# Four-head graph attention over 50000 edges, with normalised neighbour sums

A Trainium2 kernel in Tile, and a series of changes to it. Each change is traced through the code, then its result is given.

Edges are sorted by source run and destination with min/max networks on VectorE, and ScalarE sign counts locate each block's window of edges. The main loop `run` walks `ND` = 33 blocks of `BD` = 125 destinations: one-hot matmuls gather features into `psx` tiles, ScalarE takes the exponential, VectorE forms `val`, and TensorE sums into the one-bank tile `acc`, with values in columns 0:250 and denominators in 250:254. `Finish.take` copies `acc` to a half of `aT`; `project` multiplies by `Wbd` into `pf`; `invert` and `give` divide and store two blocks at a time, block 32 alone. The framework derives the waits between engines from tile accesses, and a tile's slot is reused only after its readers. A conditional fallback with the sink `Total` covers windows that are too small.

## The reference

~~~python
import numpy as np
def setup_inputs():
    num_nodes, in_features, out_features = 4096, 64, 64
    num_edges = 50000
    n_heads = 4
    return {
        "x": np.random.randn(num_nodes, in_features).astype(np.float32),
        "edge_index": np.random.randint(0, num_nodes, (2, num_edges)).astype(np.int32),
        "weight": np.random.randn(n_heads, in_features, out_features).astype(np.float32) * 0.02,
        "att_src": np.random.randn(n_heads, out_features).astype(np.float32) * 0.02,
        "att_dst": np.random.randn(n_heads, out_features).astype(np.float32) * 0.02,
    }
def reference(x: np.ndarray, edge_index: np.ndarray, weight: np.ndarray,
              att_src: np.ndarray, att_dst: np.ndarray) -> np.ndarray:
    num_nodes, in_features = x.shape
    n_heads, _, out_features = weight.shape
    x_proj = np.zeros((n_heads, num_nodes, out_features), dtype=np.float32)
    for h in range(n_heads):
        x_proj[h] = x @ weight[h]
    src_nodes = edge_index[0]
    dst_nodes = edge_index[1]
    num_edges = len(src_nodes)
    edge_scores = np.zeros((n_heads, num_edges), dtype=np.float32)
    for h in range(n_heads):
        src_att = np.sum(x_proj[h, src_nodes] * att_src[h], axis=-1)
        dst_att = np.sum(x_proj[h, dst_nodes] * att_dst[h], axis=-1)
        edge_scores[h] = src_att + dst_att
    edge_scores = np.where(edge_scores > 0, edge_scores, 0.2 * edge_scores)
    output = np.zeros((n_heads, num_nodes, out_features), dtype=np.float32)
    for h in range(n_heads):
        for i in range(num_edges):
            dst = dst_nodes[i]
            src = src_nodes[i]
            output[h, dst] += np.exp(edge_scores[h, i]) * x_proj[h, src]
    for h in range(n_heads):
        for dst in range(num_nodes):
            edges_to_dst = np.where(dst_nodes == dst)[0]
            if len(edges_to_dst) > 0:
                total = np.sum(np.exp(edge_scores[h, edges_to_dst]))
                output[h, dst] /= (total + 1e-8)
    return output.transpose(1, 0, 2).reshape(num_nodes, -1).astype(np.float32)
import numpy as _np_drawn
_drawn = setup_inputs
def setup_inputs():
    _np_drawn.random.seed(189195722)
    return _drawn()
~~~

## The kernel

This version passes the check below.

~~~python
import dataclasses
from contextlib import ExitStack
import numpy as np
import concourse.bass as bass
import concourse.tile as tile
from concourse import mybir
from concourse._compat import with_exitstack
from concourse.masks import make_identity
P = 128
ALPHA = 0.2
F32 = mybir.dt.float32
BF16 = mybir.dt.bfloat16
I32 = mybir.dt.int32
OP = mybir.AluOpType
ACTF = mybir.ActivationFunctionType
AX = mybir.AxisListType.X
PSUM = bass.MemoryType.PSUM
L = 512
RUN = 8
NR = P // RUN
RL = RUN * L
W1 = 256
W2 = 128
BD = 125
KPAD = float(1 << 24)
def av(a, off, *dims):
    return dataclasses.replace(a, offset=a.offset + off, ap=[list(a.ap[0])] + [list(d) for d in dims])
@with_exitstack
def kernel_body(ctx: ExitStack, tc: tile.TileContext, x: bass.AP, edge_index: bass.AP,
                         weight: bass.AP, att_src: bass.AP, att_dst: bass.AP, out: bass.AP):
    nc = tc.nc
    V, S, G, T = nc.vector, nc.scalar, nc.gpsimd, nc.tensor
    N, Din = x.shape
    H, _, Dout = weight.shape
    E = edge_index.shape[1]
    NB = N // P
    ND = -(-N // BD)
    NI = -(-ND // 8)
    SG = N // NR
    C = H * Dout
    CW = C + H
    XC = Din + 2 * H
    assert (N, Din, H, Dout) == (4096, 64, 4, 64)
    E0, rem = divmod(E, P)
    EL = E0 + (rem > 0)
    assert EL <= L
    t64 = edge_index.tensor
    ei = dataclasses.replace(t64, shape=[t64.shape[0], t64.shape[1], 2], dtype=I32).ap()
    skey1 = nc.dram_tensor("gat_sorted1", (1, P * L + W1), F32).ap()
    skey2 = nc.dram_tensor("gat_sorted2", (1, P * L + W2), I32).ap()
    bin_dram = nc.dram_tensor("gat_bins", (8 * NI, 2, NR, W2), BF16).ap()
    cst = ctx.enter_context(tc.tile_pool(name="cst", bufs=1))
    order = ExitStack()
    order.enter_context(tc.manual_schedule())
    eS = cst.tile([P, EL, 2], I32)
    eD = cst.tile([P, EL, 2], I32)
    EH = EL // 2
    for e in (slice(0, EH), slice(EH, E0)):
        for t, k, eng in ((eS, 0, nc.sync), (eD, 1, nc.scalar)):
            eng.dma_start(out=t[:, e, :], in_=ei[k, 0:P * E0, :].rearrange("(p e) c -> p e c", p=P)[:, e, :])
    if rem:
        r0 = rem // 32 * 32
        V.memset(eS[r0:P, E0, :], N)
        V.memset(eD[r0:P, E0, :], 0)
        for t, k, eng in ((eS, 0, nc.sync), (eD, 1, nc.scalar)):
            eng.dma_start(out=t[0:rem, E0, :], in_=ei[k, P * E0:E, :])
    pidx = cst.tile([P, 1], I32)
    G.iota(pidx[:], pattern=[[1, 1]], base=0, channel_multiplier=1)
    io = cst.tile([P, P], I32)
    G.iota(io[:], pattern=[[1, P]], base=0, channel_multiplier=0)
    ident = cst.tile([P, P], F32)
    make_identity(nc, ident[:])
    def bits(name, shift, mask):
        i = cst.tile([P, 1], I32, name=f"{name}_i")
        f = cst.tile([P, 1], F32, name=f"{name}_f")
        V.tensor_scalar(out=i[:], in0=pidx[:], scalar1=shift, scalar2=mask, op0=OP.logical_shift_right,
                        op1=OP.bitwise_and)
        G.tensor_copy(out=f[:], in_=i[:])
        return f
    sj = []
    for j in range(3):
        f = bits(f"b{j}", j, 1)
        G.tensor_scalar(out=f[:], in0=f[:], scalar1=-2.0, scalar2=1.0, op0=OP.mult, op1=OP.add)
        sj.append(f)
    sig = cst.tile([P, 1], F32)
    G.tensor_tensor(out=sig[:], in0=sj[0][:], in1=sj[1][:], op=OP.mult)
    G.tensor_tensor(out=sig[:], in0=sig[:], in1=sj[2][:], op=OP.mult)
    ioF = cst.tile([P, P], F32)
    V.tensor_copy(out=ioF[:], in_=io[:])
    nb1 = cst.tile([P, NR + 1], F32)
    V.tensor_scalar(out=nb1[:], in0=ioF[:, 0:NR + 1], scalar1=-float(SG), scalar2=0.5, op0=OP.mult, op1=OP.add)
    p8 = bits("p8", 3, 15)
    p16 = bits("p16", 4, 7)
    pm16 = bits("pm16", 0, 15)
    pm8 = bits("pm8", 0, 7)
    eps = cst.tile([P, H], BF16)
    one = cst.tile([P, P], BF16)
    nil = cst.tile([P, H], BF16)
    G.memset(one[:], 1.0)
    for t in (eps, nil):
        G.memset(t[:], 0.0)
    left = np.float32(1e-8)
    for i in range(3):
        term = left.astype(mybir.dt.np(BF16))
        G.memset(eps[32 * i:32 * i + 1, :], float(term))
        left = left - term.astype(np.float32)
    goff = cst.tile([P, 1], F32)
    G.tensor_scalar(out=goff[:], in0=p8[:], scalar1=-float(SG * N), scalar2=None, op0=OP.mult)
    nb2 = cst.tile([P, ND + 1], F32)
    G.tensor_scalar(out=nb2[:], in0=ioF[:, 0:ND + 1], scalar1=-float(BD * SG), scalar2=-float(N * SG), op0=OP.mult,
                    op1=OP.max)
    G.tensor_scalar(out=nb2[:], in0=nb2[:], scalar1=0.5, scalar2=None, op0=OP.add)
    pF = cst.tile([P, 2], F32)
    G.tensor_copy(out=pF[:, 0:1], in_=pidx[:])
    G.tensor_scalar(out=pF[:, 1:2], in0=pF[:, 0:1], scalar1=float(P), scalar2=None, op0=OP.add)
    off1 = cst.tile([P, 2], F32)
    for i in range(2):
        G.tensor_scalar(out=off1[:, i:i + 1], in0=pm8[:], scalar1=float(RL), scalar2=float(8 * i * RL),
                        op0=OP.mult, op1=OP.add)
    off2 = cst.tile([P, 1], F32)
    G.tensor_scalar(out=off2[:], in0=pm16[:], scalar1=float(RL), scalar2=None, op0=OP.mult)
    boff = cst.tile([P, NI], F32)
    pg = cst.tile([P, 1], F32)
    G.tensor_scalar(out=pg[:], in0=pm16[:], scalar1=-float(N), scalar2=None, op0=OP.mult)
    for i in range(NI):
        G.tensor_scalar(out=boff[:, i:i + 1], in0=p16[:], scalar1=-float(BD), scalar2=-float(8 * i * BD),
                        op0=OP.mult, op1=OP.add)
        G.tensor_tensor(out=boff[:, i:i + 1], in0=boff[:, i:i + 1], in1=pg[:], op=OP.add)
    m16 = cst.tile([P, 16], F32)
    G.tensor_scalar(out=m16[:], in0=ioF[:, 0:16], scalar1=p8[:, 0:1], scalar2=None, op0=OP.is_equal)
    m8 = cst.tile([P, 8], F32)
    G.tensor_scalar(out=m8[:], in0=ioF[:, 0:8], scalar1=p16[:, 0:1], scalar2=None, op0=OP.is_equal)
    sel1 = cst.tile([P, 2, P], F32)
    for i in range(2):
        G.tensor_scalar(out=sel1[:, i, :], in0=av(ioF[:], 8 * i, [0, 16], [1, 8]), scalar1=p8[:, 0:1], scalar2=None,
                        op0=OP.is_equal)
    sel2 = cst.tile([P, P], F32)
    G.tensor_scalar(out=sel2[:], in0=av(ioF[:], 0, [0, 8], [1, 16]), scalar1=p8[:, 0:1], scalar2=None,
                    op0=OP.is_equal)
    pad = cst.tile([1, W1], F32)
    G.memset(pad[:], KPAD)
    nc.gpsimd.dma_start(out=skey1[0:1, P * L:P * L + W1], in_=pad[:])
    padi = cst.tile([1, W2], I32)
    G.tensor_copy(out=padi[:], in_=pad[:, 0:W2])
    nc.gpsimd.dma_start(out=skey2[0:1, P * L:P * L + W2], in_=padi[:])
    identb = cst.tile([P, P], BF16)
    xa = cst.tile([P, NB, XC], BF16)
    AB = P + 2 * H
    adb = cst.tile([P, ND, AB], BF16)
    Wbd = cst.tile([P, 2, P], F32)
    ws1 = cst.tile([P, 2], F32)
    we1 = cst.tile([P, 2], F32)
    ws2 = cst.tile([P, NI], F32)
    we2 = cst.tile([P, NI], F32)
    most = cst.tile([1, 2], I32)
    class Sorter:
        def __init__(self, pool, first):
            self.a = [first, pool.tile([P, L], F32, name="sA"), pool.tile([P, L], F32, name="sB")]
            self.cur = 0
            self.y = pool.tile([P, L], F32, name="sY")
            self.z = pool.tile([P, L], F32, name="sZ")
        def step(self):
            s = self.a[self.cur]
            self.cur = 2 if self.cur == 1 else 1
            return s, self.a[self.cur]
        def flip(self, k, width=L):
            s, d = self.step()
            h = 1 << (k - 1)
            n = width >> k
            V.tensor_tensor(out=av(d[:], 0, [2 * h, n], [1, h]), in0=av(s[:], 0, [2 * h, n], [1, h]),
                            in1=av(s[:], 2 * h - 1, [2 * h, n], [-1, h]), op=OP.min)
            V.tensor_tensor(out=av(d[:], h, [2 * h, n], [1, h]), in0=av(s[:], h, [2 * h, n], [1, h]),
                            in1=av(s[:], h - 1, [2 * h, n], [-1, h]), op=OP.max)
        def half(self, j, width=L, to=None):
            s, d = self.step()
            d = to or d
            h = 1 << j
            n = width >> (j + 1)
            for o, op in ((0, OP.min), (h, OP.max)):
                V.tensor_tensor(out=av(d[:], o, [2 * h, n], [1, h]), in0=av(s[:], 0, [2 * h, n], [1, h]),
                                in1=av(s[:], h, [2 * h, n], [1, h]), op=op)
        def opposed(self, j):
            s, d = self.step()
            h = 1 << j
            n = L >> (j + 1)
            for o, op in ((0, OP.min), (h, OP.max)):
                V.scalar_tensor_tensor(out=av(d[:], o, [2 * h, n], [1, h]), in0=av(s[:], h, [2 * h, n], [1, h]),
                                       scalar=-1.0, in1=av(s[:], 0, [2 * h, n], [1, h]), op0=OP.mult, op1=op)
        def rows(self, first, n=L):
            w8 = -(-n // 8) * 8
            w128 = n // 128 * 128 if n % 128 <= 8 else L
            for k in range(first, 10):
                w = w8 if k <= 3 else w128 if k <= 7 else L
                self.flip(k, w)
                for j in range(k - 2, -1, -1):
                    self.half(j, w if k <= 7 or j > 6 else w128 if j > 2 else w8)
                if k == 3:
                    kept = self.cur
                if k == 7 and first <= 3:
                    assert self.cur == kept
        def turn(self):
            s, d = self.step()
            V.transpose(out=d[:], in_=s[:])
        def runs(self, to=None):
            s, d = self.step()
            V.stream_shuffle(out=self.z[:], in_=s[:], mask=[p ^ 1 for p in range(32)])
            V.tensor_scalar(out=self.y[:], in0=s[:], scalar1=sig[:, 0:1], scalar2=None, op0=OP.mult)
            V.scalar_tensor_tensor(out=d[:], in0=av(self.z[:], L - 1, [-1, L]), scalar=sig[:, 0:1], in1=self.y[:],
                                   op0=OP.mult, op1=OP.min)
            s, d = self.step()
            V.tensor_scalar(out=d[:], in0=s[:], scalar1=sj[0][:, 0:1], scalar2=None, op0=OP.mult)
            for j in range(8, -1, -1):
                self.half(j)
            for m in range(1, 3):
                self.turn()
                self.opposed(m)
                for j in range(m - 1, -1, -1):
                    self.half(j)
                self.turn()
                for j in range(8, -1, -1):
                    self.half(j, to=to if m == 2 and j == 0 else None)
            return to or self.a[self.cur]
    def store(skey, t):
        nc.sync.dma_start(out=skey[0, 0:P * L].rearrange("(p e) -> p e", p=P), in_=t[:])
    def below(pool, v, n, nbnd, nt, room):
        sgn = pool.tile([P, room + 1], F32, name="sgn")
        G.memset(sgn[:, 0:1], float(n))
        junk = pool.tile([P, n], F32, name="junk")
        for b in range(1, nt + 1):
            S.activation(out=junk[:], in_=v, func=ACTF.Sign, bias=nbnd[:, b:b + 1], scale=1.0,
                         accum_out=sgn[:, b:b + 1])
        if room > nt:
            S.copy(out=sgn[:, nt + 1:room + 1], in_=av(sgn[:], nt, [0, room - nt]))
        return sgn
    def bounds(pool, pp, sgn, nt, n, sels, off, mask, nk, ws, we):
        ni = ws.shape[1] // len(sels)
        for i, sel in enumerate(sels):
            ps = pp.tile([P, nt + 1], F32, name=f"cnt_ps{i}")
            T.matmul(out=ps[:], lhsT=sel, rhs=sgn[:], start=True, stop=True)
            cnt = pool.tile([P, nt + 1], F32, name=f"cnt{i}")
            V.tensor_scalar(out=cnt[:], in0=ps[:], scalar1=-0.5, scalar2=RUN * n / 2, op0=OP.mult, op1=OP.add)
            for o, t in ((0, ws), (1, we)):
                pick = pool.tile([P, ni, nk], F32, name=f"pick{i}{o}")
                V.tensor_tensor(out=pick[:], in0=av(cnt[:], o, [nk, ni], [1, nk]),
                                in1=av(mask[:], 0, [0, ni], [1, nk]), op=OP.mult)
                V.tensor_reduce(out=t[:, i * ni:(i + 1) * ni], in_=pick[:], axis=AX, op=OP.add)
                V.tensor_tensor(out=t[:, i * ni:(i + 1) * ni], in0=t[:, i * ni:(i + 1) * ni],
                                in1=av(off[:], i, [0, ni]), op=OP.add)
    def longest(pool, pp, ws, we, k):
        mx = pool.tile([P, ws.shape[1]], F32, name=f"mx{k}")
        V.tensor_tensor(out=mx[:], in0=we[:], in1=ws[:], op=OP.subtract)
        mx1 = pool.tile([P, 1], F32, name=f"mxr{k}")
        V.tensor_reduce(out=mx1[:], in_=mx[:], axis=AX, op=OP.max)
        mx_ps = pp.tile([1, P], F32, name=f"mx_ps{k}")
        T.transpose(out=mx_ps[:], in_=mx1[:], identity=ident[:])
        V.tensor_reduce(out=most[:, k:k + 1], in_=mx_ps[:], axis=AX, op=OP.max)
    def room(k, n):
        return nc.values_load(most[0:1, k:k + 1], min_val=0, max_val=RUN * n,
                              skip_runtime_bounds_check_because="a count of a run's edges")
    def fetch(pool, skey, start, n, to, what):
        w = start.shape[1]
        wi = pool.tile([P, w], I32, name=f"wi{what}")
        V.tensor_copy(out=wi[:], in_=start)
        for i in range(w):
            G.indirect_dma_start(out=to[:, i * n:(i + 1) * n], out_offset=None, in_=skey[:, :],
                                 in_offset=bass.IndirectOffsetOnAxis(ap=wi[:, i:i + 1], axis=1))
    def group(pool, pp, start):
        raw = pool.tile([P, L], F32, name="raw")
        fetch(pool, skey1, start, W1, raw, 1)
        kr = pool.tile([P, L], F32, name="kr")
        S.activation(out=kr[:], in_=raw[:], func=ACTF.Identity, bias=goff[:, 0:1])
        sgn = below(pool, kr[:], L, nb2, ND, 8 * NI)
        so = Sorter(pool, raw)
        so.rows(9)
        ki = pool.tile([P, L], I32, name="ki")
        store(skey2, so.runs(ki))
        bounds(pool, pp, sgn, 8 * NI, L, [sel2[:]], off2, m8, 8, ws2, we2)
    def tables(pr, pps, pp1):
        S.copy(out=identb[:], in_=ident[:])
        xf = pr.tile([P, NB, Din], F32)
        nc.scalar.dma_start(out=xf[:], in_=x.rearrange("(b p) d -> p b d", p=P))
        wS = pr.tile([Din, H, Dout], F32)
        nc.scalar.dma_start(out=wS[:], in_=weight.rearrange("h c o -> c h o"))
        attbd = pr.tile([P, 2, 4], F32)
        G.memset(attbd[:], 0.0)
        for h in range(H):
            for k, a in enumerate((att_src, att_dst)):
                nc.gpsimd.dma_start(out=attbd[(h % 2) * 64:(h % 2) * 64 + 64, h // 2, 2 * k + h % 2:2 * k + h % 2 + 1],
                                    in_=a[h:h + 1, :].rearrange("a o -> o a"))
        G.memset(Wbd[:], 0.0)
        for h in range(H):
            hh = h % 2
            nc.gpsimd.dma_start(out=Wbd[hh * 64:hh * 64 + 64, h // 2, hh * 64:hh * 64 + 64], in_=weight[h, :, :])
        uv = pr.tile([Din, 2, H], F32)
        for i in range(2):
            ps = pps.tile([P, Din], F32, tag="pp")
            T.transpose(out=ps[:], in_=wS[:, 2 * i:2 * i + 2, :], identity=ident[0:Din, 0:Din])
            wT = pr.tile([P, Din], F32, name=f"wT{i}")
            S.copy(out=wT[:], in_=ps[:])
            ps2 = pps.tile([Din, 4], F32, tag="pp")
            T.matmul(out=ps2[:], lhsT=wT[:], rhs=attbd[:, i, :], start=True, stop=True)
            S.copy(out=uv[:, :, 2 * i:2 * i + 2], in_=av(ps2[:], 0, [2, 2], [1, 2]))
        S.copy(out=xa[:, :, 2 * H:XC], in_=xf[:])
        xT = pr.tile([Din, ND * BD + P - BD], F32)
        G.memset(xT[:, N:], 0.0)
        for q in range(NB // 4):
            ps = pps.tile([Din, 4, P], F32, tag="pp")
            for i in range(4):
                T.transpose(out=ps[:, i, :], in_=xf[:, 4 * q + i, :], identity=ident[:])
            S.copy(out=xT[:, 4 * q * P:4 * (q + 1) * P], in_=ps[:])
        for k, (n, step, to) in enumerate(((NB, P, xa[:, :, 0:2 * H]), (ND, BD, adb[:, :, P:AB]))):
            ps = pp1.tile([P, n, H], F32, name=f"at_ps{k}")
            for b in range(n):
                T.matmul(out=ps[:, b, :], lhsT=xT[:, b * step:b * step + P], rhs=uv[:, k, :], start=(b == 0), stop=True,
                         skip_group_check=True)
            S.copy(out=to[:, :, 0:H], in_=ps[:])
            S.mul(out=to[:, :, H:2 * H], in_=ps[:], mul=ALPHA)
        S.copy(out=adb[:, :, 0:P], in_=av(identb[:], 0, [0, ND], [1, P]))
    NT = NR
    AW = 2 * BD + H
    class Windows:
        def __init__(self, pool, start):
            self.win = pool.tile([P, NI, W2], I32, name="win")
            self.t = pool.tile([P, NI, 2, W2], I32, name="t")
            self.tb = pool.tile([P, NI, 2, W2], BF16, name="tb")
            fetch(pool, skey2, start, W2, self.win[:].rearrange("p i e -> p (i e)"), 2)
        def unpack(self, i, *engs):
            t, tb = self.t[:, i], self.tb[:, i]
            V.tensor_scalar(out=t[:, 1, :], in0=self.win[:, i, :], scalar1=SG - 1, scalar2=None, op0=OP.bitwise_and)
            V.tensor_scalar(out=t[:, 0, :], in0=self.win[:, i, :], scalar1=8, scalar2=None,
                            op0=OP.logical_shift_right)
            (S.copy if i == 0 else V.tensor_copy)(out=tb[:, 1, :], in_=t[:, 1, :])
            V.tensor_scalar(out=tb[:, 0, :], in0=t[:, 0, :], scalar1=boff[:, i:i + 1], scalar2=None, op0=OP.add)
            for k, eng in enumerate(engs):
                eng.dma_start(out=dataclasses.replace(bin_dram[8 * i, k], ap=[[2 * NR * W2, 8], [W2, NR], [1, W2]]),
                              in_=self.tb[:, i, k, :])
    CH = ((0, 6), (6, 6), (12, 4))
    S0 = P + 2 * H
    XW = 208
    PW = 256
    class Blocks:
        def __init__(self, ctx, sink):
            pool = lambda **kw: ctx.enter_context(tc.tile_pool(**kw))
            self.bcp = pool(name="bc", bufs=4)
            self.bp = pool(name="blk", bufs=2)
            self.psx = pool(name="ps_x", bufs=2, space=PSUM)
            self.psa = pool(name="ps_a", bufs=1, space=PSUM)
            self.sink = sink
            self.bc, self.oh, self.ex, self.xs, self.wv, self.val = ({} for _ in range(6))
        def load(self, b):
            if b < ND:
                t = self.bcp.tile([P, 2, NT * W2], BF16, name="bc")
                nc.sync.dma_start(out=t[:], in_=dataclasses.replace(bin_dram[b], ap=[[0, P], [NT * W2, 2],
                                                                                    [1, NT * W2]]))
                self.bc[b] = t
        def spread(self, b, tb):
            bc = self.bc[b] = self.bcp.tile([P, 2, NT * W2], BF16, name="bc")
            for c, (t0, n) in enumerate(CH):
                ps = self.psx.tile([P, CH[0][1], PW], F32, name="ps")
                for i in range(n):
                    T.matmul(out=ps[:, i, :], lhsT=av(identb[:], b * NT + t0 + i, [0, P]), rhs=tb, start=(i % 2 == 0),
                             stop=True, skip_group_check=True)
                (S.copy if c < 2 else V.tensor_copy)(out=av(bc[:], t0 * W2, [W2, n], [NT * W2, 2], [1, W2]),
                                                     in_=av(ps[:], 0, [PW, n], [W2, 2], [1, W2]))
                if c == 1:
                    self.onehot(b, *CH[0])
            for c in (1, 2):
                self.onehot(b, *CH[c])
        def onehot(self, b, t0=0, nt=NT, halves=(0, 1)):
            if b >= ND:
                return
            if t0 == 0 and halves[0] == 0:
                self.oh[b] = self.bp.tile([P, 3, NT * W2], BF16, name="oh")
            oh, bc = self.oh[b], self.bc[b]
            e = slice(t0 * W2, (t0 + nt) * W2)
            for i in halves:
                if i == 0:
                    V.tensor_scalar(out=oh[:, 0:2, e], in0=bc[:, :, e], scalar1=pF[:, 0:1], scalar2=None,
                                    op0=OP.is_equal)
                else:
                    V.tensor_scalar(out=oh[:, 2, e], in0=bc[:, 1, e], scalar1=pF[:, 1:2], scalar2=None,
                                    op0=OP.is_equal)
        def gather(self, b, c):
            if b >= ND:
                return
            oh = self.oh[b]
            if c == 0:
                self.ex[b] = self.bp.tile([P, 2, H, NT, 2], BF16, name="ex")
                self.xs[b] = self.bp.tile([P, NT, XW], BF16, name="xs")
            ex, xs = self.ex[b], self.xs[b]
            t0, n = CH[c]
            ps = self.psx.tile([P, CH[0][1], PW], F32, name="ps")
            for i in range(n):
                t = t0 + i
                e = slice(t * W2, (t + 1) * W2)
                T.matmul(out=ps[:, i, P:P + XC], lhsT=oh[:, 1, e], rhs=xa[:, 2 * t, :], start=(i % 2 == 0), stop=False,
                         skip_group_check=True)
                T.matmul(out=ps[:, i, 0:S0], lhsT=oh[:, 0, e], rhs=adb[:, b, :], start=False, stop=False,
                         skip_group_check=True)
            for i in range(n):
                t = t0 + i
                T.matmul(out=ps[:, i, P:P + XC], lhsT=oh[:, 2, t * W2:(t + 1) * W2], rhs=xa[:, 2 * t + 1, :],
                         start=False, stop=True, skip_group_check=True)
            S.activation(out=av(ex[:], 2 * t0, [2, n], [2 * NT, 2 * H], [1, 2]),
                         in_=av(ps[:], P, [PW, n], [1, 2 * H], [0, 2]), func=ACTF.Exp)
            S.copy(out=xs[:, t0:t0 + n, 0:P + XC], in_=ps[:, 0:n, 0:P + XC])
            if c == len(CH) - 1:
                self.oh.pop(b), self.bc.pop(b)
        def weights(self, b):
            if b >= ND:
                return
            ex = self.ex.pop(b)
            wv = self.bp.tile([P, H, NT, 2], BF16, name="wv")
            V.tensor_tensor(out=wv[:], in0=ex[:, 0], in1=ex[:, 1], op=OP.max)
            self.wv[b] = wv
        def values(self, b, parts=1):
            xs, wv = self.xs[b], self.wv[b]
            val = self.bp.tile([P, NT, C], BF16, name="val")
            n = H // parts
            for h in range(0, H, n):
                V.tensor_tensor(out=av(val[:], h * Dout, [Dout, n], [C, NT], [1, Din]),
                                in0=av(xs[:], S0, [0, n], [XW, NT], [1, Din]),
                                in1=av(wv[:], h * 2 * NT, [2, n * NT], [0, Din // 2], [1, 2]), op=OP.mult)
            self.val[b] = val
        def sums(self, b, k):
            xs = self.xs[b]
            if k < 0:
                self.acc = self.psa.tile([P, AW], F32, name="acc")
                wv = self.wv.pop(b)
                T.matmul(out=self.acc[:, 2 * BD:AW], lhsT=one[:], rhs=self.sink.first[:], start=True, stop=False,
                         skip_group_check=True)
                for t in range(NT):
                    T.matmul(out=self.acc[:, 2 * BD:AW], lhsT=xs[:, t, 0:P],
                             rhs=av(wv[:], 2 * t, [2 * NT, H]), start=False, stop=(t == NT - 1), skip_group_check=True)
                return
            val = self.val[b]
            for t in range(NT):
                T.matmul(out=self.acc[:, k * BD:(k + 1) * BD], lhsT=val[:, t, k * P:(k + 1) * P],
                         rhs=xs[:, t, 0:BD], start=False, stop=(t == NT - 1), skip_group_check=True)
            if k == 1:
                self.val.pop(b), self.xs.pop(b)
                self.sink.take(b, self.acc[:])
        def run(self, also={}):
            for c in range(len(CH)):
                self.gather(0, c)
            self.onehot(1)
            self.weights(0)
            for b in range(ND):
                self.load(b + 4)
                self.values(b, 2 if b == ND - 1 else 1)
                self.gather(b + 1, 0)
                if b:
                    self.sink.project(b - 1)
                self.sums(b, -1)
                self.gather(b + 1, 1)
                self.gather(b + 1, 2)
                pair = b and b % 2 == 0
                if pair:
                    self.sink.invert(2)
                self.onehot(b + 2, halves=(0,))
                self.weights(b + 1)
                self.onehot(b + 2, halves=(1,))
                if pair:
                    self.sink.give(b - 2, 2)
                self.sums(b, 0)
                self.sums(b, 1)
                if b in also:
                    also[b]()
            self.sink.project(ND - 1)
            n = 2 - ND % 2
            self.sink.invert(n)
            self.sink.give(ND - n, n)
    class Finish:
        def __init__(self, ctx):
            self.first = eps
            self.fp = ctx.enter_context(tc.tile_pool(name="fin", bufs=2))
            self.psf = ctx.enter_context(tc.tile_pool(name="ps_f", bufs=1, space=PSUM))
        def take(self, b, acc):
            if b % 2 == 0:
                self.aT = self.fp.tile([P, 2, AW], F32, name="aT")
                self.pf = self.psf.tile([P, 2, C], F32, name="pf")
            S.copy(out=self.aT[:, b % 2, :], in_=acc)
        def project(self, b):
            for k in range(2):
                T.matmul(out=self.pf[:, b % 2, k * P:(k + 1) * P], lhsT=self.aT[:, b % 2, k * BD:k * BD + P],
                         rhs=Wbd[:, k, :], start=(b % 2 == 0 and k == 0), stop=True, skip_group_check=True)
        def invert(self, n):
            self.inv = self.fp.tile([P, 2, H], F32, name="inv")
            V.reciprocal(out=self.inv[0:BD, 0:n], in_=self.aT[0:BD, 0:n, 2 * BD:AW])
        def give(self, b, n):
            res = self.fp.tile([P, 2, H, Dout], F32, name="res")
            V.tensor_tensor(out=res[0:BD, 0:n], in0=av(self.pf[0:BD], 0, [Dout, n * H], [1, Dout]),
                            in1=av(self.inv[0:BD], 0, [1, n * H], [0, Dout]), op=OP.mult)
            for i in range(n):
                m = min(BD, N - (b + i) * BD)
                nc.sync.dma_start(out=out[(b + i) * BD:(b + i) * BD + m, :],
                                  in_=res[0:m, i].rearrange("p h o -> p (h o)"))
    class Total:
        def __init__(self, total):
            self.first = nil
            self.total = total
        def take(self, b, acc):
            V.tensor_tensor(out=self.total[:, b, :], in0=acc, in1=self.total[:, b, :], op=OP.add)
        def project(self, b):
            pass
        def invert(self, n):
            pass
        def give(self, b, n):
            pass
    def advance(pool, ws, we, w, what):
        n = ws.shape[1]
        at = pool.tile([P, n], F32, name=f"at{what}")
        gone = pool.tile([P, n], F32, name=f"gone{what}")
        V.tensor_tensor(out=gone[:], in0=ws[:], in1=we[:], op=OP.is_ge)
        V.tensor_scalar(out=at[:], in0=ws[:], scalar1=-1.0, scalar2=float(P * L), op0=OP.mult, op1=OP.add)
        V.tensor_tensor(out=at[:], in0=at[:], in1=gone[:], op=OP.mult)
        V.tensor_tensor(out=at[:], in0=at[:], in1=ws[:], op=OP.add)
        V.tensor_scalar(out=ws[:], in0=ws[:], scalar1=float(w), scalar2=None, op0=OP.add)
        return at
    with tc.tile_pool(name="sort1", bufs=1) as so1, tc.tile_pool(name="pre", bufs=1) as pr, \
            tc.tile_pool(name="pps", bufs=2, space=PSUM) as pps, \
            tc.tile_pool(name="pp1", bufs=1, space=PSUM) as pp1:
        sli = so1.tile([P, EL], I32)
        tF = so1.tile([P, EL], F32)
        uF = so1.tile([P, EL], F32)
        key = so1.tile([P, L], F32)
        so = Sorter(so1, key)
        for t in (key, so.a[2]):
            V.memset(t[:, EL:L], KPAD)
        sgn = below(so1, av(eS[:], 0, [2, EL]), EL, nb1, NR, NR)
        for e, n in ((0, EH), (EH, EL - EH)):
            src = av(eS[:], 2 * e, [2, n])
            dst = av(eD[:], 2 * e, [2, n])
            c = slice(e, e + n)
            V.tensor_scalar(out=sli[:, c], in0=src, scalar1=SG - 1, scalar2=None, op0=OP.bitwise_and)
            V.tensor_scalar(out=tF[:, c], in0=sli[:, c], scalar1=1.0 - N, scalar2=None, op0=OP.mult)
            V.scalar_tensor_tensor(out=uF[:, c], in0=dst, scalar=float(SG), in1=tF[:, c], op0=OP.mult, op1=OP.add)
            V.scalar_tensor_tensor(out=key[:, c], in0=src, scalar=float(N), in1=uF[:, c], op0=OP.mult, op1=OP.add)
        tables(pr, pps, pp1)
        so.rows(1, EL)
        store(skey1, so.runs())
        bounds(so1, pp1, sgn, NR, EL, [sel1[:, 0, :], sel1[:, 1, :]], off1, m16, NR, ws1, we1)
    with tc.tile_pool(name="sort2", bufs=1) as so2, tc.tile_pool(name="pp2", bufs=1, space=PSUM) as pp2:
        group(so2, pp2, ws1[:])
        win = Windows(cst, ws2[:])
        longest(so2, pp2, ws1, we1, 0)
        longest(so2, pp2, ws2, we2, 1)
        n1, n2 = room(0, EL), room(1, L)
        warm = pp2.tile([P, L], F32, name="warm")
        for i in range(6):
            T.matmul(out=warm[:], lhsT=identb[:], rhs=adb[:, 0:4, 0:P], start=True, stop=True)
    with ExitStack() as st:
        blocks = Blocks(st, Finish(st))
        win.unpack(0, nc.sync, nc.scalar)
        for b in range(1, 4):
            blocks.load(b)
        for i in range(1, 4):
            win.unpack(i, nc.sync, nc.sync)
        blocks.spread(0, win.tb[:, 0])
        blocks.run({i - 3: lambda i=i: win.unpack(i, nc.sync, nc.sync) for i in range(4, NI)})
    order.close()
    with tc.If((n1 > W1) | (n2 > W2)):
        with tc.tile_pool(name="all", bufs=1) as al:
            total = al.tile([P, ND, AW], F32)
            V.memset(total[:], 0.0)
            with tc.For_i(0, n1, W1):
                at1 = advance(al, ws1, we1, W1, 1)
                with tc.tile_pool(name="sort3", bufs=1) as so3, tc.tile_pool(name="pp3", bufs=1, space=PSUM) as pp3:
                    group(so3, pp3, at1[:])
                    longest(so3, pp3, ws2, we2, 1)
                m2 = room(1, L)
                with tc.For_i(0, m2, W2):
                    with ExitStack() as st:
                        win = Windows(st.enter_context(tc.tile_pool(name="win", bufs=1)), advance(al, ws2, we2, W2, 2)[:])
                        for i in range(NI):
                            win.unpack(i, nc.sync, nc.scalar)
                        blocks = Blocks(st, Total(total))
                        for b in range(4):
                            blocks.load(b)
                        blocks.onehot(0)
                        blocks.run()
            with ExitStack() as st:
                V.tensor_scalar(out=total[:, :, 2 * BD:AW], in0=total[:, :, 2 * BD:AW], scalar1=1e-8, scalar2=None,
                                op0=OP.add)
                fin = Finish(st)
                for b in range(ND):
                    fin.take(b, total[:, b, :])
                    fin.project(b)
                    if b % 2 or b == ND - 1:
                        fin.invert(b % 2 + 1)
                        fin.give(b - b % 2, b % 2 + 1)
_INS = ['x', 'edge_index', 'weight', 'att_src', 'att_dst']
_OUTS = [((4096, 256), 'float32')]
def kernel(**inputs):
    import numpy as _np
    import concourse.bacc as _bacc
    import concourse.tile as _tile
    from concourse import mybir as _mybir
    from concourse.bass_utils import run_bass_kernel_spmd as _run
    nc = _bacc.Bacc("TRN2", target_bir_lowering=False, num_devices=1)
    arrays, args = {}, []
    for name in _INS:
        a = _np.ascontiguousarray(inputs[name])
        if a.dtype.kind in "iu":
            a = a.astype(_np.int64)
        arrays[f"in_{name}_dram"] = a
        args.append(nc.dram_tensor(f"in_{name}_dram", a.shape, _mybir.dt.from_np(a.dtype), kind="ExternalInput").ap())
    for i, (shape, dtype) in enumerate(_OUTS):
        dt = _mybir.dt.from_np(_np.dtype(dtype))
        args.append(nc.dram_tensor(f"out_{i}_dram", shape, dt, kind="ExternalOutput").ap())
    with _tile.TileContext(nc) as tc:
        kernel_body(tc, *args)
    r = _run(nc, [arrays], core_ids=[0])
    got = tuple(r.results[0][f"out_{i}_dram"] for i in range(len(_OUTS)))
    return got[0]
~~~

## The check

Each version is built for the chip and then run in the instruction-level simulator with its race detector on. The run must end, and the outputs must be finite and agree with the reference within bounds. A version can fail by a data race (a PSUM bank conflict among them), a semaphore race, a deadlock, NaN or inf, wrong values, a read of memory that it has not written, or a refusal by the build. The simulator fills memory that was never written with NaN and refuses most reads of bytes that still belong to an earlier tile. Tile gives a tile its slot at its first write; tiles of one tag take their slots in the order in which the code first writes them, while other ready work may be reordered; a deadlock over slots is found when the kernel is built.

## Change 1, to the kernel above

~~~diff
--- before.py
+++ after.py
@@ -424,22 +424,31 @@
             self.val[b] = val
         def sums(self, b, k):
             xs = self.xs[b]
+            apart = b == ND - 1 and self.sink.apart
             if k < 0:
                 self.acc = self.psa.tile([P, AW], F32, name="acc")
+                self.to = [self.acc[:, i * BD:(i + 1) * BD] for i in range(2)]
+                if apart:
+                    self.to = [self.psx.tile([P, CH[0][1], PW], F32, name="ps")[:, 0, 0:BD] for i in range(2)]
                 wv = self.wv.pop(b)
                 T.matmul(out=self.acc[:, 2 * BD:AW], lhsT=one[:], rhs=self.sink.first[:], start=True, stop=False,
                          skip_group_check=True)
                 for t in range(NT):
                     T.matmul(out=self.acc[:, 2 * BD:AW], lhsT=xs[:, t, 0:P],
                              rhs=av(wv[:], 2 * t, [2 * NT, H]), start=False, stop=(t == NT - 1), skip_group_check=True)
+                if apart:
+                    self.sink.take(b, self.acc[:, 2 * BD:AW], 2 * BD)
                 return
             val = self.val[b]
             for t in range(NT):
-                T.matmul(out=self.acc[:, k * BD:(k + 1) * BD], lhsT=val[:, t, k * P:(k + 1) * P],
-                         rhs=xs[:, t, 0:BD], start=False, stop=(t == NT - 1), skip_group_check=True)
+                T.matmul(out=self.to[k], lhsT=val[:, t, k * P:(k + 1) * P], rhs=xs[:, t, 0:BD],
+                         start=apart and t == 0, stop=(t == NT - 1), skip_group_check=True)
+            if apart:
+                self.sink.take(b, self.to[k], k * BD)
+            elif k == 1:
+                self.sink.take(b, self.acc[:])
             if k == 1:
                 self.val.pop(b), self.xs.pop(b)
-                self.sink.take(b, self.acc[:])
         def run(self, also={}):
             for c in range(len(CH)):
                 self.gather(0, c)
@@ -456,7 +465,7 @@
                 self.gather(b + 1, 2)
                 pair = b and b % 2 == 0
                 if pair:
-                    self.sink.invert(2)
+                    self.sink.invert(b - 2, 2)
                 self.onehot(b + 2, halves=(0,))
                 self.weights(b + 1)
                 self.onehot(b + 2, halves=(1,))
@@ -468,44 +477,50 @@
                     also[b]()
             self.sink.project(ND - 1)
             n = 2 - ND % 2
-            self.sink.invert(n)
-            self.sink.give(ND - n, n)
+            self.sink.invert(ND - n, n)
+            self.sink.give(ND - n, n, 2)
     class Finish:
         def __init__(self, ctx):
             self.first = eps
+            self.apart = True
+            self.aT, self.pf = {}, {}
             self.fp = ctx.enter_context(tc.tile_pool(name="fin", bufs=2))
             self.psf = ctx.enter_context(tc.tile_pool(name="ps_f", bufs=1, space=PSUM))
-        def take(self, b, acc):
-            if b % 2 == 0:
-                self.aT = self.fp.tile([P, 2, AW], F32, name="aT")
-                self.pf = self.psf.tile([P, 2, C], F32, name="pf")
-            S.copy(out=self.aT[:, b % 2, :], in_=acc)
+        def take(self, b, acc, at=0):
+            if b % 2 == 0 and acc.shape[-1] != BD:
+                self.aT[b // 2] = self.fp.tile([P, 2, AW], F32, name="aT")
+                self.pf[b // 2] = self.psf.tile([P, 2, C], F32, name="pf")
+            S.copy(out=self.aT[b // 2][:, b % 2, at:at + acc.shape[-1]], in_=acc)
         def project(self, b):
             for k in range(2):
-                T.matmul(out=self.pf[:, b % 2, k * P:(k + 1) * P], lhsT=self.aT[:, b % 2, k * BD:k * BD + P],
+                T.matmul(out=self.pf[b // 2][:, b % 2, k * P:(k + 1) * P], lhsT=self.aT[b // 2][:, b % 2, k * BD:k * BD + P],
                          rhs=Wbd[:, k, :], start=(b % 2 == 0 and k == 0), stop=True, skip_group_check=True)
-        def invert(self, n):
+        def invert(self, b, n):
             self.inv = self.fp.tile([P, 2, H], F32, name="inv")
-            V.reciprocal(out=self.inv[0:BD, 0:n], in_=self.aT[0:BD, 0:n, 2 * BD:AW])
-        def give(self, b, n):
+            V.reciprocal(out=self.inv[0:BD, 0:n], in_=self.aT[b // 2][0:BD, 0:n, 2 * BD:AW])
+        def give(self, b, n, parts=1):
             res = self.fp.tile([P, 2, H, Dout], F32, name="res")
-            V.tensor_tensor(out=res[0:BD, 0:n], in0=av(self.pf[0:BD], 0, [Dout, n * H], [1, Dout]),
-                            in1=av(self.inv[0:BD], 0, [1, n * H], [0, Dout]), op=OP.mult)
-            for i in range(n):
-                m = min(BD, N - (b + i) * BD)
-                nc.sync.dma_start(out=out[(b + i) * BD:(b + i) * BD + m, :],
-                                  in_=res[0:m, i].rearrange("p h o -> p (h o)"))
+            nh = H // parts
+            for k, eng in zip(range(parts), (nc.sync, nc.scalar)):
+                h = slice(k * nh, (k + 1) * nh)
+                V.tensor_tensor(out=res[0:BD, 0:n, h], in0=av(self.pf[b // 2][0:BD], k * nh * Dout, [C, n], [Dout, nh], [1, Dout]),
+                                in1=av(self.inv[0:BD], k * nh, [H, n], [1, nh], [0, Dout]), op=OP.mult)
+                for i in range(n):
+                    m = min(BD, N - (b + i) * BD)
+                    eng.dma_start(out=out[(b + i) * BD:(b + i) * BD + m, k * nh * Dout:(k + 1) * nh * Dout],
+                                  in_=res[0:m, i, h].rearrange("p h o -> p (h o)"))
     class Total:
         def __init__(self, total):
             self.first = nil
+            self.apart = False
             self.total = total
         def take(self, b, acc):
             V.tensor_tensor(out=self.total[:, b, :], in0=acc, in1=self.total[:, b, :], op=OP.add)
         def project(self, b):
             pass
-        def invert(self, n):
+        def invert(self, b, n):
             pass
-        def give(self, b, n):
+        def give(self, b, n, parts=1):
             pass
     def advance(pool, ws, we, w, what):
         n = ws.shape[1]
@@ -587,7 +602,7 @@
                     fin.take(b, total[:, b, :])
                     fin.project(b)
                     if b % 2 or b == ND - 1:
-                        fin.invert(b % 2 + 1)
+                        fin.invert(b - b % 2, b % 2 + 1)
                         fin.give(b - b % 2, b % 2 + 1)
 _INS = ['x', 'edge_index', 'weight', 'att_src', 'att_dst']
 _OUTS = [((4096, 256), 'float32')]
~~~

For the last block under `Finish`, the two value sums go to separate `psx` tiles, each evacuated on its own, and the final `give` is split into two halves on two DMA queues. Two things are to be checked: whether the three partial `take` calls fill every `aT` column that `project` and `invert` read, and whether `aT`, `pf` and `ps` slots are released before their next first write.

`ND` is 33, so the last block is b = 32, which is even. In `sums(32, -1)` the argument `self.acc[:, 2 * BD:AW]` is 4 wide, so `aT[16]` and `pf[16]` are made and columns 250:254 are copied. The two later calls pass 125 columns, equal to `BD`, so no new tile is made and they fill 0:125 and 125:250 of the same `aT[16]`. `project(32)` reads 0:128 and 125:253 and `invert(32, 1)` reads 250:254, all written. In between, `self.sink.invert(b - 2, 2)` indexes `aT[15]`, which blocks 30 and 31 filled.

`aT` has two slots. `aT[14]` was last read by `invert(28, 2)` in iteration 30, so its slot is free for `aT[16]` while `aT[15]` keeps the other. `pf` has one slot; `pf[16]` is first written by `project(32)`, after `give(30, 2)` has read `pf[15]`. The `gather(33, ...)` calls return, so the two `ps` tiles follow `gather(32, 1)` and `gather(32, 2)`, whose copies precede. Each sum opens with `start` true in its own banks.

Verdict: it passes the check.

Result: the version passed the check.

## Change 2, on top of change 1

~~~diff
--- before.py
+++ after.py
@@ -441,14 +441,11 @@
                 return
             val = self.val[b]
             for t in range(NT):
-                T.matmul(out=self.to[k], lhsT=val[:, t, k * P:(k + 1) * P], rhs=xs[:, t, 0:BD],
-                         start=apart and t == 0, stop=(t == NT - 1), skip_group_check=True)
-            if apart:
-                self.sink.take(b, self.to[k], k * BD)
-            elif k == 1:
-                self.sink.take(b, self.acc[:])
+                T.matmul(out=self.acc[:, k * BD:(k + 1) * BD], lhsT=val[:, t, k * P:(k + 1) * P],
+                         rhs=xs[:, t, 0:BD], start=False, stop=(t == NT - 1), skip_group_check=True)
             if k == 1:
                 self.val.pop(b), self.xs.pop(b)
+                self.sink.take(b, self.acc[:])
         def run(self, also={}):
             for c in range(len(CH)):
                 self.gather(0, c)
~~~

Every block's value sums return to `acc` with one whole `take` at the end, while the last block's early `take` of the denominator columns stays. Two things are to be checked: whether the second `aT` and `pf` made for the last block get slots and hold all that `project` and `invert` read, and whether `acc` keeps accumulating correctly around the early read.

At b = 32 the early call passes 4 columns, so a first `aT[16]` and `pf[16]` are made and 250:254 copied. The closing `self.sink.take(b, self.acc[:])` is 254 wide and b is even, so both entries are replaced. The first `aT[16]` is only written, in the slot that `aT[14]` left; the first `pf[16]` and the two `ps` tiles in `self.to` are never written and take no slot. The second `aT[16]` is first written after `invert(30, 2)`, the last reader of `aT[15]`, so a slot is free. It receives all 254 columns, which cover 0:128, 125:253 and 250:254. The second `pf[16]` is first written by `project(32)`, after `give(30, 2)`.

In `acc` the only matmul with `start=True` writes 250:254. The Trainium skill's PSUM page says that it clears the written-bits of the whole bank, so the first matmul on 0:125 and on 125:250 overwrites and the other 15 add. The early `S.copy` reads finished denominators, and a ScalarE access changes no bits. The framework serialises accesses by different engines to one bank of a tile, so the copy and the value matmuls, which share the bank of `acc`, do not collide. The accumulation is intact.

Verdict: it passes the check.

Result: the version passed the check.

## Change 3, to the kernel above

~~~diff
--- before.py
+++ after.py
@@ -487,14 +487,17 @@
         def invert(self, n):
             self.inv = self.fp.tile([P, 2, H], F32, name="inv")
             V.reciprocal(out=self.inv[0:BD, 0:n], in_=self.aT[0:BD, 0:n, 2 * BD:AW])
-        def give(self, b, n):
+        def give(self, b, n, parts=1):
             res = self.fp.tile([P, 2, H, Dout], F32, name="res")
-            V.tensor_tensor(out=res[0:BD, 0:n], in0=av(self.pf[0:BD], 0, [Dout, n * H], [1, Dout]),
-                            in1=av(self.inv[0:BD], 0, [1, n * H], [0, Dout]), op=OP.mult)
-            for i in range(n):
-                m = min(BD, N - (b + i) * BD)
-                nc.sync.dma_start(out=out[(b + i) * BD:(b + i) * BD + m, :],
-                                  in_=res[0:m, i].rearrange("p h o -> p (h o)"))
+            nh = H // parts
+            for k, eng in zip(range(parts), (nc.sync, nc.scalar)):
+                h = slice(k * nh, (k + 1) * nh)
+                V.tensor_tensor(out=res[0:BD, 0:n, h], in0=av(self.pf[0:BD], k * nh * Dout, [C, n], [Dout, nh], [1, Dout]),
+                                in1=av(self.inv[0:BD], k * nh, [H, n], [1, nh], [0, Dout]), op=OP.mult)
+                for i in range(n):
+                    m = min(BD, N - (b + i) * BD)
+                    eng.dma_start(out=out[(b + i) * BD:(b + i) * BD + m, k * nh * Dout:(k + 1) * nh * Dout],
+                                  in_=res[0:m, i, h].rearrange("p h o -> p (h o)"))
     class Total:
         def __init__(self, total):
             self.first = nil
~~~

`Finish.give` gains a `parts` argument, default 1, and does its multiply and output DMAs per group of heads, alternating between two DMA queues. Two things are to be checked: whether the new patterns over `pf` and `inv` address the same elements as before for both values of `n`, and whether the `res` slices written and stored cover each block's 256 output columns.

`pf` is `[P, 2, C]` with `C` = 256 and `inv` is `[P, 2, H]` with `H` = 4. No call passes `parts`, so it is 1, `nh` is 4 and `k` takes only 0. The new pattern `[C, n], [Dout, nh], [1, Dout]` visits offsets 256·i + 64·h + o; the old `[Dout, n * H], [1, Dout]` visited 64·(4i + h) + o, the same number. For `inv`, `[H, n], [1, nh], [0, Dout]` gives 4i + h against the old 4i + h. This holds for n = 2 and for n = 1, where i is only 0.

`h` is `slice(0, 4)`, so `res[0:BD, 0:n, h]` writes all four heads of each block in use. Of the two queues, `zip` with `range(1)` takes only `nc.sync`. Each store sends `res[0:m, i, h]`, 4 × 64 = 256 values per row, to columns 0:256 of `out`. `m` is 125 for blocks 0 to 31 and 4096 − 4000 = 96 for block 32, so 4096 rows are covered once. The two-argument `Total.give` still receives two arguments.

Verdict: it passes the check.

Result: the version passed the check.
